# A change to a kernel

A Trainium2 kernel in Tile. Each change is traced through the code before it is run; then its result is given, and at the end why.

## The inputs

From the reference program:

~~~python
D_MODEL = 1024
BATCH = 1
SEQ = 1024
DEPTH = 1
FOX_HEAD_DIM = 64
FOX_HEADS = (D_MODEL // 2) // FOX_HEAD_DIM
FOX_WIDTH = FOX_HEADS * FOX_HEAD_DIM
RET_HEAD_DIM = 128
RET_HEADS = (D_MODEL - FOX_WIDTH) // RET_HEAD_DIM
RET_WIDTH = RET_HEADS * RET_HEAD_DIM
MIX_WIDTH = FOX_WIDTH + RET_WIDTH
D_FF = 256 * int(math.ceil(8 * D_MODEL / 3 / 256))
CONV_WIDTH = 3
Q_BLOCK = 128
RET_CHUNK = 128
ROPE_BASE = 10000.0
LN_EPS = 1e-5
GN_EPS = 1e-6
ALPHA = (2 * DEPTH) ** 0.25
BETA = (8 * DEPTH) ** -0.25
IN_SIZES = [FOX_WIDTH, FOX_WIDTH, FOX_WIDTH, FOX_HEADS,
            RET_WIDTH, RET_WIDTH, RET_WIDTH, RET_WIDTH]
IN_COLS = sum(IN_SIZES)
IN_SPLITS = [int(v) for v in np.cumsum(IN_SIZES)[:-1]]
kernel_name = "fox_retnet_hymba_deepnorm_adaln_layer"
_drawn_inputs = setup_inputs
def setup_inputs(seed: int = 0) -> dict:
    key = jax.random.key(seed)
    ks = jax.random.split(key, 16)
    f32 = jnp.float32
    x = jax.random.normal(ks[0], (BATCH, SEQ, D_MODEL), f32)
    c = jax.random.normal(ks[1], (BATCH, D_MODEL), f32)
    w_ada = jax.random.normal(ks[2], (DEPTH, D_MODEL, 6 * D_MODEL), f32) * D_MODEL ** -0.5
    b_ada = 0.01 * jax.random.normal(ks[3], (DEPTH, 6 * D_MODEL), f32)
    col_scale = np.ones((IN_COLS,), np.float32)
    fv0 = 2 * FOX_WIDTH
    col_scale[fv0:fv0 + FOX_WIDTH] = BETA
    rv0 = 3 * FOX_WIDTH + FOX_HEADS + 2 * RET_WIDTH
    col_scale[rv0:rv0 + RET_WIDTH] = BETA
    w_in = (jax.random.normal(ks[4], (DEPTH, D_MODEL, IN_COLS), f32)
            * D_MODEL ** -0.5 * jnp.asarray(col_scale))
    b_f = 2.0 + 0.1 * jax.random.normal(ks[5], (DEPTH, FOX_HEADS), f32)
    w_out = jax.random.normal(ks[6], (DEPTH, MIX_WIDTH, D_MODEL), f32) * MIX_WIDTH ** -0.5 * BETA
    ln1_g = 1.0 + 0.02 * jax.random.normal(ks[7], (DEPTH, D_MODEL), f32)
    ln1_b = 0.02 * jax.random.normal(ks[8], (DEPTH, D_MODEL), f32)
    w_up = jax.random.normal(ks[9], (DEPTH, D_MODEL, 2 * D_FF), f32) * D_MODEL ** -0.5 * BETA
    conv_w = jax.random.normal(ks[10], (DEPTH, CONV_WIDTH, 2 * D_FF), f32) * CONV_WIDTH ** -0.5
    conv_b = 0.02 * jax.random.normal(ks[11], (DEPTH, 2 * D_FF), f32)
    w_down = jax.random.normal(ks[12], (DEPTH, D_FF, D_MODEL), f32) * D_FF ** -0.5 * BETA
    ln2_g = 1.0 + 0.02 * jax.random.normal(ks[13], (DEPTH, D_MODEL), f32)
    ln2_b = 0.02 * jax.random.normal(ks[14], (DEPTH, D_MODEL), f32)
    return {"x": x, "c": c, "w_ada": w_ada, "b_ada": b_ada, "w_in": w_in,
            "b_f": b_f, "w_out": w_out, "ln1_g": ln1_g, "ln1_b": ln1_b,
            "w_up": w_up, "conv_w": conv_w, "conv_b": conv_b, "w_down": w_down,
            "ln2_g": ln2_g, "ln2_b": ln2_b}
def setup_inputs(seed=0):
    import zlib
    import numpy as np
    out = dict(_drawn_inputs(seed))
    spreads = {}
    factors = {'b_ada': 8.0,
     'b_f': 64.0,
     'ln1_g': 7.872,
     'ln1_b': 8.283,
     'conv_b': 8.0,
     'ln2_g': 7.517,
     'ln2_b': 7.871}
    for name, (base, spread) in spreads.items():
        noise = np.random.default_rng([zlib.crc32(name.encode()), seed]).standard_normal(out[name].shape)
        drawn = base * np.exp(spread * noise) if base else spread * noise
        out[name] = __import__('jax').numpy.asarray(drawn.astype(out[name].dtype))
    for name, factor in factors.items():
        out[name] = (out[name] * factor).astype(out[name].dtype)
    return out
~~~

## The kernel

This version passes the check below. Parts that the changes do not touch are left out, as marked.

~~~python
from contextlib import ExitStack
import concourse.bass as bass
import concourse.tile as tile
from concourse import mybir
from concourse.masks import make_identity
from concourse._compat import with_exitstack
F32 = mybir.dt.float32
F32R = mybir.dt.float32r
BF16 = mybir.dt.bfloat16
I32 = mybir.dt.int32
AF = mybir.ActivationFunctionType
ALU = mybir.AluOpType
P = 128
S = 1024
D = 1024
NT = S // P
ND = D // P
FH = 8
RH = 4
DFF = 2816
NFF = DFF // P
ALPHA = 2.0 ** 0.25
LN_EPS = 1e-5
GN_EPS = 1e-6
BIG = 1e30
# ... lines 26 to 50 left out
):
    nc = tc.nc
    PS = bass.MemoryType.PSUM
    cp = ctx.enter_context(tc.tile_pool(name="cp", bufs=1))
    sp = ctx.enter_context(tc.tile_pool(name="sp", bufs=1))
    dp = ctx.enter_context(tc.tile_pool(name="dp", bufs=1, space=bass.MemoryType.DRAM))
    NB = {"H": 16, "VM": 10, "R": 3, "X": 16, "S": 2, "T": 4}
    def slot(tag, shape, dtype, name):
        return sp.tile(shape, dtype, tag=tag, bufs=NB[tag], name=name)
    def tmp(shape, dtype, name):
        return sp.tile(shape, dtype, tag="T", bufs=4, name=name)
    def small(shape, name):
        return sp.tile(shape, F32, tag="s", bufs=24, name=name)
    def f(ap):
        return ap.bitcast(F32)
    ident = cp.tile([P, P], F32, tag="ident", name="ident")
    make_identity(nc, ident)
    identb = cp.tile([P, P], BF16, tag="identb", name="identb")
    nc.vector.tensor_copy(identb, ident)
    epsc = cp.tile([P, 1], F32, tag="epsc", name="epsc")
    nc.vector.memset(epsc, LN_EPS)
    ones = cp.tile([P, P], F32, tag="ones", name="ones")
    nc.vector.memset(ones, 1.0)
    maskb = cp.tile([P, P], BF16, tag="maskb", name="maskb")
# ... lines 75 to 79 left out
    tri = cp.tile([P, P], F32, tag="tri", name="tri")
# ... lines 81 to 85 left out
    cs = cp.tile([P, ND], F32, tag="cs", name="cs")
    nc.sync.dma_start(cs, cT)
    bcol = cp.tile([P, 4, ND], F32, tag="bcol", name="bcol")
    nc.sync.dma_start(bcol, b_cols)
    cse = small([P, ND], "cse")
    nc.scalar.activation(cse, cs, AF.Exp, scale=-1.0)
# ... lines 92 to 98 left out
    mod2 = cp.tile([P, 2, ND], F32, tag="mod2", name="mod2")
    g_row = cp.tile([P, D], F32, tag="g_row", name="g_row")
    def rsqrt(y, t, n, name):
        nc.vector.tensor_scalar(
            out=y.bitcast(I32), in0=t.bitcast(I32), scalar1=-0.5,
            scalar2=float(0x5F3759DF), op0=ALU.mult, op1=ALU.add,
        )
        w = small([P, n], f"w{name}")
        for _ in range(3):
            if n == 1:
                nc.vector.scalar_tensor_tensor(
                    out=w, in0=y, scalar=t, in1=y, op0=ALU.mult, op1=ALU.mult
                )
            else:
                nc.vector.tensor_tensor(out=w, in0=y, in1=y, op=ALU.mult)
                nc.vector.tensor_tensor(out=w, in0=w, in1=t, op=ALU.mult)
            nc.vector.tensor_scalar(
                out=w, in0=w, scalar1=-0.5, scalar2=1.5, op0=ALU.mult, op1=ALU.add
            )
            nc.vector.tensor_tensor(out=y, in0=y, in1=w, op=ALU.mult)
    ps = ctx.enter_context(tc.tile_pool(name="ps", bufs=1, space=PS))
    def bank2(name):
        return ps.tile([P, 1024], F32, tag="A", bufs=2, name=name)
    def bank(name):
        return ps.tile([P, 512], F32, tag="B", bufs=4, name=name)
    def bcast_rows(src, n):
        return bass.AP(tensor=src.tensor, offset=src.offset, ap=[[0, P], [1, n]])
    gates = dp.tile([2, D], F32, tag="gates", name="gates")
    def mod_part(m, k, st):
        if k == 0:
            st["acc"] = slot("VM", [P, D], F32, f"macc{m}")
        acc = st["acc"]
        a = st["a"]
        if k == 0:
            nc.vector.tensor_scalar(
                out=acc, in0=a, scalar1=cs[:, 0:1], scalar2=None, op0=ALU.mult
            )
        else:
            nc.vector.scalar_tensor_tensor(
                out=acc, in0=a, scalar=cs[:, k:k + 1], in1=acc,
                op0=ALU.mult, op1=ALU.add,
            )
    def mod_end(m, acc):
        if m < 2:
# ... lines 143 to 148 left out
            nc.vector.tensor_tensor(
                out=mod2[:, m, :], in0=pt[:, :ND], in1=bcol[:, 2 + m, :], op=ALU.add
            )
            return
        row = slot("R", [1, D], F32, f"grow{m}")
        nc.sync.dma_start(row, b_rows[m - 2:m - 1, :])
        for n in range(2):
            sl = slice(n * 512, (n + 1) * 512)
            pt = bank(f"mr{m}_{n}")
            nc.tensor.matmul(pt[0:1, :], ones[:, 0:1], acc[:, sl], start=True, stop=True)
            nc.vector.tensor_tensor(
                out=row[:, sl], in0=row[:, sl], in1=pt[0:1, :], op=ALU.add
            )
        nc.sync.dma_start(gates[m - 2:m - 1, :], row)
    hhi, hlo = [], []
    def ret_w(h, j, raw):
        tag = "X" if h % 2 == 0 else "VM"
        w = slot(tag, [P, 2, 512], F32R, f"wr{h}_{j}")
        nc.scalar.copy(w[:, 0, :], raw)
        eng = nc.vector if h == 1 else nc.gpsimd
        eng.tensor_tensor(out=w[:, 1, :], in0=raw, in1=f(w[:, 0, :]), op=ALU.subtract)
        return w
    def three(pt, ahi, alo, whi, wlo, start, stop):
        nc.tensor.matmul(pt, ahi, whi, start=start, stop=False)
        nc.tensor.matmul(pt, ahi, wlo, start=False, stop=False)
        nc.tensor.matmul(pt, alo, whi, start=False, stop=stop)
    blk = tc.block(name='r', schedule_with_timeline_sim=True)
    blk.__enter__()
    fa = [bank2(f"fa{i}") for i in range(2)]
    first = [fa[0][:, :512], fa[0][:, 512:], fa[1][:, :512], fa[1][:, 512:]]
    first += [bank(f"fb{i}") for i in range(3)]
    m1 = bank("m1")
    w0 = []
    mod1 = cp.tile([P, ND, 2], F32, tag="mod1", name="mod1")
    DIRECT = {0: 2, 1: 2}
    def h_slice(j):
        a = [slot("VM", [P, 4, 256], F32, f"ada1_{j}_{k}") for k in range(2)]
        for k in range(2):
            nc.sync.dma_start(a[k], ada1[j, :, 4 * k:4 * k + 4, :])
        xt = slot("X", [P, S], F32, f"xt{j}")
        nc.sync.dma_start(xt, xT[j * P:(j + 1) * P, :])
        raw = slot("R", [P, 512], F32, f"wrr0_{j}")
        nc.sync.dma_start(raw, w_ret[0, :, j, :])
        w0.append(ret_w(0, j, raw))
        acc = tmp([P, 256], F32, f"acc1_{j}")
        for k in range(ND - DIRECT.get(j, 0)):
            src = a[k // 4][:, k % 4, :]
            if k == 0:
                nc.vector.tensor_scalar(
                    out=acc, in0=src, scalar1=cs[:, 0:1], scalar2=None, op0=ALU.mult
                )
            else:
                nc.vector.scalar_tensor_tensor(
                    out=acc, in0=src, scalar=cs[:, k:k + 1], in1=acc,
                    op0=ALU.mult, op1=ALU.add,
                )
        return a, acc, xt
    def h_mod(j, a, acc, xt):
        pt = m1[:, 2 * j:2 * j + 2]
        for i in range(2):
# ... lines 209 to 223 left out
        sc, sh = mod1[:, j, 0:1], mod1[:, j, 1:2]
        nc.scalar.activation(hi, xt, AF.Identity, scale=sc, bias=sh)
        nc.scalar.activation(xt, xt, AF.Identity, scale=sc, bias=sh)
        nc.gpsimd.tensor_tensor(out=lo, in0=xt, in1=f(hi), op=ALU.subtract)
        hhi.append(hi)
        hlo.append(lo)
    hs = [h_slice(0), h_slice(1), h_slice(2)]
    h_mod(0, *hs[0])
    h_mod(1, *hs[1])
    for j in range(ND):
        if j + 3 < ND:
            hs.append(h_slice(j + 3))
        hi, lo = hhi[j], hlo[j]
        for c in range(7):
            if c == 3 and j + 2 < ND:
                h_mod(j + 2, *hs[j + 2])
            t = hi[:, c * P:(c + 1) * P]
            nc.tensor.matmul(first[c], t, w0[j][:, 0, :], start=(j == 0), stop=False)
            nc.tensor.matmul(first[c], t, w0[j][:, 1, :], start=False, stop=False)
        for c in range(7):
            nc.tensor.matmul(first[c], lo[:, c * P:(c + 1) * P], w0[j][:, 0, :],
                             start=False, stop=(j == ND - 1))
    tr = slot("S", [P, 2, NT, 64], F32, "trig")
    nc.sync.dma_start(tr, trig)
    dec = slot("S", [P, RH, P], F32, "dec")
    nc.sync.dma_start(dec, decay)
    rc = cp.tile([P, 3, RH], F32, tag="rc", name="rc")
    nc.sync.dma_start(rc, rcols)
    mixR = dp.tile([RH, P, S], F32, tag="mixR", name="mixR")
    def ret_load(h, j, ws):
        raw = slot("R", [P, 2, 512], F32, f"wrr{h}_{j}")
        nc.sync.dma_start(raw, w_ret[h, :, j:j + 2, :])
        ws.append(ret_w(h, j, raw[:, 0, :]))
        ws.append(ret_w(h, j + 1, raw[:, 1, :]))
    def ret_proj(h, c, ws, part, pt):
        if part == 0:
            pt = bank2(f"rp{h}_{c}")[:, :512]
        for j in range(4 * part, 4 * part + 4):
            three(pt, hhi[j][:, c * P:(c + 1) * P], hlo[j][:, c * P:(c + 1) * P],
                  ws[j][:, 0, :], ws[j][:, 1, :], j == 0, j == ND - 1)
        return pt
    def ret_evac(h, c, pt, st):
        row = st["st"][c // 2][:, c % 2, :]
        nc.scalar.copy(row, pt)
        qk = row[:, 0:256].rearrange("p (a b d) -> p a b d", a=2, b=2)
        cos = tr[:, 0, c, :]
        sb = tr[:, 1, c, :].unsqueeze(1).to_broadcast([P, 2, 64])
        t2 = tmp([P, 2, 2, 64], F32, f"rt{h}_{c}")
        nc.gpsimd.tensor_tensor(out=t2[:, :, 0, :], in0=qk[:, :, 1, :], in1=sb, op=ALU.mult)
        nc.gpsimd.tensor_tensor(out=t2[:, :, 1, :], in0=qk[:, :, 0, :], in1=sb, op=ALU.mult)
        nc.vector.tensor_tensor(
            out=qk, in0=qk, in1=cos.unsqueeze(1).unsqueeze(1).to_broadcast([P, 2, 2, 64]),
            op=ALU.mult,
        )
        nc.vector.tensor_tensor(
            out=qk[:, :, 0, :], in0=qk[:, :, 0, :], in1=t2[:, :, 0, :], op=ALU.subtract
        )
        nc.vector.tensor_tensor(
            out=qk[:, :, 1, :], in0=qk[:, :, 1, :], in1=t2[:, :, 1, :], op=ALU.add
        )
    def ret_a(h, c, st):
        row = st["st"][c // 2][:, c % 2, :]
        pq = bank(f"pq{h}_{c}")
        nc.tensor.transpose(pq[:, 0:128], row[:, 0:P], ident)
        nc.tensor.transpose(pq[:, 128:256], row[:, P:2 * P], ident)
        qkT = tmp([P, 256], F32, f"qkT{h}_{c}")
        nc.scalar.copy(qkT, pq[:, 0:256])
        st["qkT", c] = qkT
        if c < NT - 1:
            kz = sp.tile([P, P], F32, tag="kz", bufs=1, name=f"kz{h}_{c}")
            nc.vector.tensor_scalar(
                out=kz, in0=row[:, P:2 * P], scalar1=rc[:, 0, h:h + 1], scalar2=None,
                op0=ALU.mult,
            )
            st["kz"] = kz
    def ret_b(h, c, st):
        row = st["st"][c // 2][:, c % 2, :]
        qkT, v = st["qkT", c], row[:, 2 * P:3 * P]
        pS = bank(f"pS{h}_{c}")
        nc.tensor.matmul(pS[:, 0:128], qkT[:, 128:256], qkT[:, 0:128], start=True, stop=True)
        if c < NT - 1:
            nc.tensor.matmul(pS[:, 128:256], st["kz"], v, start=True, stop=True)
        sT = sp.tile([P, P], F32, tag="sT", bufs=1, name=f"sT{h}_{c}")
        nc.vector.tensor_tensor(out=sT, in0=pS[:, 0:128], in1=dec[:, h, :], op=ALU.mult)
        st["sT"] = sT
        if c < NT - 1:
            R = sp.tile([P, P], F32, tag="Rs", bufs=2, name=f"R{h}_{c}")
            if c == 0:
                nc.vector.tensor_copy(R, pS[:, 128:256])
            else:
                nc.vector.scalar_tensor_tensor(
                    out=R, in0=st["R"][-1], scalar=rc[:, 1, h:h + 1], in1=pS[:, 128:256],
                    op0=ALU.mult, op1=ALU.add,
                )
            st["R"].append(R)
    def ret_c(h, c, st):
        row = st["st"][c // 2][:, c % 2, :]
        q, k, v, g = (row[:, i * P:(i + 1) * P] for i in range(4))
        po = bank(f"po{h}_{c}")
        nc.tensor.matmul(po[:, 0:128], st["sT"], v, start=True, stop=(c == 0))
        if c > 0:
            nc.tensor.matmul(
                po[:, 0:128], st["qkT", c][:, 0:128], st["R"][c - 1], start=False, stop=True
            )
        bs = small([P, 6], f"bs{h}_{c}")
        nc.vector.bn_stats(out=bs, in_=po[:, 0:128])
        nc.scalar.copy(q, po[:, 0:128])
        nc.vector.bn_aggr(out=st["mv"][:, c, :], in_=bs)
        nc.scalar.activation(k, g, AF.Exp, scale=-1.0)
        nc.vector.tensor_scalar(out=k, in0=k, scalar1=1.0, scalar2=None, op0=ALU.add)
        nc.vector.reciprocal(k, k)
        nc.vector.tensor_tensor(out=g, in0=g, in1=k, op=ALU.mult)
    def ret_norm(h, st):
        t = small([P, NT], f"gt{h}")
        nc.vector.tensor_scalar(
            out=t, in0=st["mv"][:, :, 1], scalar1=rc[:, 2, h:h + 1], scalar2=None,
            op0=ALU.mult,
        )
        nc.vector.tensor_scalar(
            out=t, in0=t, scalar1=rc[:, 2, h:h + 1], scalar2=GN_EPS,
            op0=ALU.mult, op1=ALU.add,
        )
        r = small([P, NT], f"gr{h}")
        rsqrt(r, t, NT, f"g{h}")
        nc.vector.tensor_scalar(
            out=r, in0=r, scalar1=rc[:, 2, h:h + 1], scalar2=None, op0=ALU.mult
        )
        st["r"] = r
    def ret_gate(h, c, st):
        row = st["st"][c // 2][:, c % 2, :]
        o, g = row[:, 0:P], row[:, 3 * P:4 * P]
        nc.vector.tensor_scalar(
            out=o, in0=o, scalar1=st["mv"][:, c, 0:1], scalar2=st["r"][:, c:c + 1],
            op0=ALU.subtract, op1=ALU.mult,
        )
        nc.gpsimd.tensor_tensor(out=o, in0=o, in1=g, op=ALU.mult)
    def ret_out(h, half, st):
        pt = bank(f"py{h}_{half}")
        for i in range(4):
            c = half * 4 + i
            nc.tensor.transpose(
                pt[:, i * P:(i + 1) * P], st["st"][c // 2][:, c % 2, 0:P], ident
            )
        for q in range(2):
            yt = tmp([P, 256], F32, f"yt{h}_{half}_{q}")
            nc.scalar.copy(yt, pt[:, q * 256:(q + 1) * 256])
            s0 = half * 512 + q * 256
            nc.sync.dma_start(mixR[h, :, s0:s0 + 256], yt)
    wv = []
    def v_load(j):
        raw = slot("R", [P, 2, 520], F32, f"wvr{j}")
        nc.sync.dma_start(raw, w_v[:, j:j + 2, :])
        for i in range(2):
            w = slot("X", [P, 2, 520], F32R, f"wv{j + i}")
            nc.scalar.copy(w[:, 0, :], raw[:, i, :])
            nc.gpsimd.tensor_tensor(
                out=w[:, 1, :], in0=raw[:, i, :], in1=f(w[:, 0, :]), op=ALU.subtract
            )
            wv.append(w)
    sts = []
    def ret_state(h):
        sts.append({
            "st": [slot("X", [P, 2, 512], F32, f"rst{h}_{i}") for i in range(4)],
            "mv": sp.tile([P, NT, 2], F32, tag="mv", bufs=2, name=f"mv{h}"),
            "R": [],
        })
    mst = {}
    items = []
    OUT = {4: 0, 6: 1}
    for n in range(RH * NT):
        items.append((n, ret_a, n))
        if n > 0:
            items.append((n, ret_c, n - 1))
            c = n % NT
            if n >= NT:
                if c == 0:
                    items.append((n, ret_norm, n - 1))
                pair = range(2 * c - 2, 2 * c) if 1 <= c <= 4 else ()
                items += [(n, ret_gate, n - c - NT + k) for k in pair]
                if c in OUT:
                    items.append((n, ret_out, n - c - NT + OUT[c]))
        items.append((n, ret_b, n))
    last = RH * NT - 1
    head3 = last + 1 - NT
    items += [(last, ret_c, last), (last + 2, ret_norm, last)]
    items += [(last + 3 + k // 2, ret_gate, head3 + k) for k in range(NT)]
    items += [(last + 8, ret_out, head3), (last + 10, ret_out, head3 + 1)]
    def emit(m, count):
        if items and m - items[0][0] >= 2:
            count += 2
        while count > 0 and items and items[0][0] <= m:
            _, fn, n = items.pop(0)
            h, c = divmod(n, NT)
            if fn is ret_norm:
                fn(h, sts[h])
            elif fn in (ret_gate, ret_out):
                fn(h, c, sts[h])
            else:
                fn(h, c, sts[h])
                count -= 1
    def mod_load(n):
        m, k = divmod(n, ND)
        if m < 4:
            mst["next"] = slot("R", [P, D], F32, f"ada2_{m}_{k}")
            nc.sync.dma_start(mst["next"], ada2[m, k])
    def mod_piece(n):
        m, k = divmod(n, ND)
        if m < 4:
            mst["a"] = mst["next"]
            mod_load(n + 1)
            mod_part(m, k, mst)
            if k == ND - 1:
                mod_end(m, mst["acc"])
    ret_state(0)
    for c in range(7):
        ret_evac(0, c, first[c], sts[0])
    ws, nws = w0, []
    for j in range(0, ND, 2):
        ret_load(1, j, nws)
    mod_load(0)
    for m in range(NT - 1, RH * NT):
        h, c = divmod(m, NT)
        if c == 0:
            ret_state(h)
            ws, nws = nws, []
        pt = ret_proj(h, c, ws, 0, None)
        emit(m - 1, 2)
        ret_proj(h, c, ws, 1, pt)
        ret_evac(h, c, pt, sts[h])
        emit(m - 1, 1)
        if m >= NT:
            mod_piece(m - NT)
        if h > 0 and 3 <= c < 7:
            if h < RH - 1:
                ret_load(h + 1, 2 * (c - 3), nws)
            else:
                v_load(2 * (c - 3))
    blk.__exit__(None, None, None)
    def fox_w(h):
        raw = slot("R", [P, ND, P], F32, f"wqkr{h}")
        nc.sync.dma_start(raw, w_qk[h])
        whi = slot("X", [P, ND, P], F32R, f"wqh{h}")
        wlo = slot("X", [P, ND, P], F32R, f"wql{h}")
        nc.scalar.copy(whi, raw)
        for q in range(2):
            sl = slice(4 * q, 4 * q + 4)
            nc.vector.tensor_tensor(
                out=wlo[:, sl, :], in0=raw[:, sl, :], in1=f(whi[:, sl, :]), op=ALU.subtract
            )
        return whi, wlo
    bfb = cp.tile([P, FH], F32, tag="bfb", name="bfb")
    nc.sync.dma_start(bfb, bcast_rows(b_f, FH))
    L = cp.tile([P, NT, FH], F32, tag="L", name="L")
    V2 = [slot("VM", [P, NT, P], F32R, f"V2_{h}") for h in range(FH)]
    cum_d = dp.tile([64, P], F32, tag="cum_d", name="cum_d")
    def v_proj(c, n):
        n0, n1 = (0, 256) if n == 0 else (256, 520)
        pt = bank2(f"vp{c}_{n}") if c % 2 else bank(f"vp{c}_{n}")
        for j in range(ND):
            three(pt[:, :n1 - n0], hhi[j][:, c * P:(c + 1) * P],
                  hlo[j][:, c * P:(c + 1) * P],
                  wv[j][:, 0, n0:n1], wv[j][:, 1, n0:n1], j == 0, j == ND - 1)
        if n == 1:
            nc.vector.tensor_tensor(
                out=L[:, c, :], in0=pt[:, 256:264], in1=bfb, op=ALU.add
            )
        for i in range(4):
            h = 4 * n + i
            a, b = (0, 64) if h % 2 == 0 else (64, 0)
            nc.scalar.copy(V2[h][:, c, a:a + 64], pt[:, i * 64:(i + 1) * 64])
            nc.vector.tensor_tensor(
                out=V2[h][:, c, b:b + 64], in0=pt[:, i * 64:(i + 1) * 64],
                in1=f(V2[h][:, c, a:a + 64]), op=ALU.subtract,
            )
    def lt(name):
        return sp.tile([P, NT, FH], F32, tag="lt", bufs=4, name=name)
    def log_forget():
        e = lt("le")
        nc.scalar.activation(e, L, AF.Abs)
        nc.scalar.activation(e, e, AF.Exp, scale=-1.0)
        z = lt("lz")
        nc.vector.tensor_scalar(out=z, in0=e, scalar1=2.0, scalar2=None, op0=ALU.add)
        nc.vector.reciprocal(z, z)
        nc.vector.tensor_tensor(out=z, in0=z, in1=e, op=ALU.mult)
        z2 = lt("lz2")
        nc.vector.tensor_tensor(out=z2, in0=z, in1=z, op=ALU.mult)
        nc.vector.tensor_scalar(
            out=e, in0=z2, scalar1=1.0 / 17.0, scalar2=1.0 / 15.0, op0=ALU.mult, op1=ALU.add
        )
        for k in (13, 11, 9, 7, 5, 3, 1):
            nc.vector.tensor_tensor(out=e, in0=e, in1=z2, op=ALU.mult)
            nc.vector.tensor_scalar(
                out=e, in0=e, scalar1=1.0 / k, scalar2=None, op0=ALU.add
            )
        nc.vector.scalar_tensor_tensor(
            out=e, in0=e, scalar=2.0, in1=z, op0=ALU.mult, op1=ALU.mult
        )
        nc.vector.tensor_scalar(out=L, in0=L, scalar1=0.0, scalar2=None, op0=ALU.min)
        nc.vector.tensor_tensor(out=L, in0=L, in1=e, op=ALU.subtract)
        Lp = lt("lp")
        nc.vector.memset(Lp[:, 0, :], 0.0)
        for c in range(1, NT):
            nc.vector.tensor_tensor(
                out=Lp[:, c, :], in0=Lp[:, c - 1, :], in1=L[:, c - 1, :], op=ALU.add
            )
        return Lp
    def cum_forget(Lp):
        pc = bank("pcum")
        nc.tensor.matmul(pc[:, :64], tri, L.rearrange("p c h -> p (c h)"),
                         start=True, stop=False)
        nc.tensor.matmul(pc[:, :64], ones, Lp.rearrange("p c h -> p (c h)"),
                         start=False, stop=True)
        cum = lt("cum")
        cumr = cum.rearrange("p c h -> p (c h)").rearrange("p (h c) -> p h c", h=FH)
        nc.vector.tensor_copy(cumr, pc[:, :64].rearrange("p (c h) -> p h c", h=FH))
        return cum
    def cum_store(cum):
        pc = bank("pcumT")
        nc.tensor.transpose(pc[:64, :P], cum.rearrange("p c h -> p (c h)"), ident)
        cumT = tmp([64, P], F32, "cumT")
        nc.vector.tensor_copy(cumT, pc[:64, :P])
        nc.sync.dma_start(cum_d, cumT)
    for q in range(2 * NT):
        n, c = 1 - q // NT, q % NT
        v_proj(c, n)
        emit(RH * NT + q, 2)
        if q % 2 == 0:
            mod_piece(RH * NT - NT + q // 2)
        if q == 3:
            w = fox_w(0)
        if q == 9:
            Lp = log_forget()
        if q == 11:
            cum = cum_forget(Lp)
            nw = fox_w(1)
        if q == 12:
            cum_store(cum)
    mixF = {}
    def fox_alloc(h):
        t = {n: slot("X", [P, S], F32R, f"{n}{h}") for n in ("qh", "ql", "ks")}
        t["nb"] = slot("X" if h < 2 else "VM", [P, S], F32, f"nb{h}")
        nc.sync.dma_start(t["nb"], bass.AP(
            tensor=cum_d.tensor, offset=cum_d.offset + h * S, ap=[[0, P], [1, S]]))
        return t
    def fox_proj(h, w, T, t, part):
        whi, wlo = w
        qh, ql, ks = T["qh"], T["ql"], T["ks"]
        sl = slice(t * 512, (t + 1) * 512)
        if part == 0:
            T["pt"] = bank(f"qk{h}_{t}")
# ... lines 574 to 580 left out
        if part == 3:
            nc.scalar.activation(qh[:64, sl], pt[:64], AF.Copy, scale=-0.125)
            nc.scalar.copy(ks[:64, sl], pt[64:])
            nc.vector.scalar_tensor_tensor(
# ... lines 585 to 592 left out
    def fox_scores(h, i, T):
        qh, ql, ks, nb = T["qh"], T["ql"], T["ks"], T["nb"]
        span = (i + 1) * P
        tag = "S" if i % 2 == 0 else "R" if h < FH - 1 else "VM"
        Ssb = slot(tag, [P, S], F32, f"S{h}_{i}")
        cuts = [(0, min(max(span, 256), 512))]
        if span > 512:
            cuts.append((512, max(span, 768)))
        mn = small([P, 1], f"mn{h}_{i}")
        qs = slice(i * P, (i + 1) * P)
        pt = bank2(f"ps{h}_{i}")
        for k0, k1 in cuts:
            last = k0 <= i * P < k1
            nc.tensor.matmul(pt[:, k0:k1], qh[:, qs], ks[:, k0:k1], start=True, stop=False)
            nc.tensor.matmul(pt[:, k0:k1], ql[:, qs], ks[:, k0:k1],
                             start=False, stop=not last)
            if last:
                nc.tensor.matmul(pt[:, i * P:(i + 1) * P], identb, maskb,
                                 start=False, stop=True)
        nc.vector.tensor_tensor_reduce(
            out=Ssb[:, :span], in0=pt[:, :span], in1=nb[:, :span], scale=1.0, scalar=3e38,
            op0=ALU.add, op1=ALU.min, accum_out=mn,
        )
        den = small([P, 1], f"dn{h}_{i}")
        nc.scalar.activation(
            Ssb[:, :span], Ssb[:, :span], AF.Exp, scale=-1.0, bias=mn, accum_out=den,
        )
        nc.vector.reciprocal(den, den)
        nc.gpsimd.tensor_tensor(
            out=Ssb[:, :span], in0=Ssb[:, :span], in1=den.to_broadcast([P, span]),
# ... lines 623 to 625 left out
    PT = {}
    def fox_turn(h, i, Ssb):
        g, qo = divmod(i, 2)
        nkb = 2 * g + 2
        if qo == 0:
# ... lines 631 to 648 left out
    def fox_pv(h, g):
        odd = h % 2
        nkb = 2 * g + 2
        pts = PT.pop((h, g))
        pv = bank(f"pv{h}_{g}")
        for kb in range(nkb):
            for u in range(2):
                nc.tensor.matmul(
                    pv[:, :256], V2[h][:, kb, :], pts[kb // 4][u][:, kb % 4, :],
                    start=(kb == 0 and u == 0), stop=(kb == nkb - 1 and u == 1),
                )
        a, b = (0, 64) if not odd else (64, 0)
        dst = mixF[h // 4, g // 2][a:a + 64, (h // 2) % 2, (g % 2) * 256:(g % 2) * 256 + 256]
        nc.scalar.copy(dst, pv[b:b + 64, :256])
        nc.vector.tensor_tensor(out=dst, in0=pv[a:a + 64, :256], in1=dst, op=ALU.add)
    lnc = cp.tile([P, 2, ND], F32, tag="lnc", name="lnc")
    nc.sync.dma_start(lnc, ln1_cols)
    AB = cp.tile([P, 2, ND], F32, tag="AB", name="AB")
    nc.vector.tensor_tensor(out=AB, in0=lnc, in1=mod2[:, 0:1, :].to_broadcast([P, 2, ND]),
                            op=ALU.mult)
    nc.vector.tensor_tensor(out=AB[:, 1, :], in0=AB[:, 1, :], in1=mod2[:, 1, :], op=ALU.add)
    def ln_stats(acc, nm):
        bs = small([P, 2, 6], f"lbs{nm}")
        for n in range(2):
            nc.vector.bn_stats(out=bs[:, n, :], in_=acc[:, n * 512:(n + 1) * 512])
        mv = small([P, 2], f"lmv{nm}")
        nc.vector.bn_aggr(out=mv, in_=bs)
        r = small([P, 1], f"lr{nm}")
        nc.scalar.activation(r, mv[:, 1:2], AF.Sqrt, bias=epsc)
        nc.vector.reciprocal(r, r)
        return mv[:, 0:1], r
    def layer_norm_(acc, nm):
        mu, r = ln_stats(acc, nm)
        nb_ = small([P, 1], f"lnb{nm}")
        nc.vector.scalar_tensor_tensor(
            out=nb_, in0=mu, scalar=-1.0, in1=r, op0=ALU.mult, op1=ALU.mult
        )
        nc.scalar.activation(acc, acc, AF.Identity, scale=r, bias=nb_)
    accs = []
    h2 = {}
    lrow = {}
    def residual(i):
        if i % 4 == 0:
            for k in range(2):
                lrow[k] = slot("X" if i == 0 else "H", [P, D], F32, f"lrow{k}_{i}")
                nc.sync.dma_start(lrow[k], bcast_rows(ln_rows[k], D))
                nc.scalar.activation(lrow[k], lrow[k], AF.Copy, scale=ALPHA)
        nc.gpsimd.tensor_tensor(out=accs[i], in0=accs[i], in1=lrow[0], op=ALU.mult)
        nc.gpsimd.tensor_tensor(out=accs[i], in0=accs[i], in1=lrow[1], op=ALU.add)
    def h2_tiles(i):
        half, q0 = i // 4, (i % 4) * P
# ... lines 700 to 704 left out
        for q in range(2):
# ... lines 706 to 709 left out
            for jp in range(2 * q, 2 * q + 2):
                t_ = tmp([P, 2, P], F32, f"hf{i}_{jp}")
                for b in range(2):
                    j = 2 * jp + b
                    nc.scalar.activation(
                        t_[:, b, :], pt[:, (j % 4) * P:(j % 4 + 1) * P], AF.Identity,
                        scale=AB[:, 0, j:j + 1], bias=AB[:, 1, j:j + 1],
                    )
                dh = h2[jp, half, 0][:, :, q0:q0 + P]
# ... lines 719 to 723 left out
    def wo_load(m):
        wraw[m] = slot("X", [P, D], F32, f"wor{m}")
        nc.sync.dma_start(wraw[m], w_out[m * P:(m + 1) * P, :])
    def wo_split(m):
        raw = wraw[m]
        hi = slot("H", [P, D], F32R, f"woh{m}")
        lo = slot("H", [P, D], F32R, f"wol{m}")
        nc.scalar.copy(hi, raw)
        eng = nc.gpsimd if m in (1, 2, 3, 5) else nc.vector
        eng.tensor_tensor(out=lo, in0=raw, in1=f(hi), op=ALU.subtract)
        wo[m] = (hi, lo)
    sos, mxs, ops = {}, {}, {}
    def x_load(i):
        acc = slot("VM", [P, D], F32, f"acc{i}")
        nc.sync.dma_start(acc, x[i * P:(i + 1) * P, :])
        accs.append(acc)
    def op_load(i):
        so = slot("X" if i < 2 else "S", [P, S], F32, f"so{i}")
        sos[i] = so
        nc.sync.dma_start(
            so[:, 0:512].rearrange("p (h s) -> p h s", h=RH),
            mixR[:, :, i * P:(i + 1) * P].rearrange("h d s -> d h s"),
        )
# ... lines 747 to 760 left out
    def op_mm(i, m4):
        if m4 == 1:
            ops[i] = bank2(f"op{i}")
        s_ = mxs[i, m4]
        for n in range(2):
            sl = slice(n * 512, (n + 1) * 512)
            for m in range(4 * m4, 4 * m4 + 4):
                three(ops[i][:, sl], s_[:, 0, m % 4, :], s_[:, 1, m % 4, :],
                      wo[m][0][:, sl], wo[m][1][:, sl], m == 4, m == 3)
    def op_end(i):
        acc, t_ = accs[i], sos[i][:, 512:1024]
        for n in range(2):
            sl = slice(n * 512, (n + 1) * 512)
            nc.vector.tensor_tensor(out=t_, in0=ops[i][:, sl], in1=g_row[:, sl], op=ALU.mult)
            nc.vector.scalar_tensor_tensor(
                out=acc[:, sl], in0=acc[:, sl], scalar=ALPHA, in1=t_,
                op0=ALU.mult, op1=ALU.add,
            )
        layer_norm_(acc, f"a{i}")
    LAG = 3
    LOADS = {1: (4,), 2: (5, 6), 3: (7,), 4: (0,), 5: (1,), 6: (2,), 7: (3,)}
    SPLITS = {5: (4,), 6: (5,), 7: (6, 7), 8: (0, 1), 9: (2, 3)}
    T = {0: fox_alloc(0)}
# ... lines 784 to 787 left out
    def proj(h, i):
        if i < 3:
            fox_proj(h, w, T[h], 1, i + 1)
        elif h + 1 < FH:
            fox_proj(h + 1, w, T[h + 1], *divmod(i - 3, 4))
    for s_ in range(FH * NT + LAG + 1):
        h, i = divmod(s_, NT)
        if h < FH:
            if i == 0:
                if h % 4 == 0:
                    for half in range(2):
                        mixF[h // 4, half] = slot("VM", [P, 2, 512], F32, f"mixF{h // 4}_{half}")
            if i == 3:
                w = nw
                if h + 1 < FH:
                    T[h + 1] = fox_alloc(h + 1)
            if i >= 3:
                proj(h, i)
            Sb[s_] = fox_scores(h, i, T[h])
            if i == 4 and h + 2 < FH:
                nw = fox_w(h + 2)
        r = s_ - LAG - 1
        if r >= 0 and r % 2 == 1:
            fox_pv(r // NT, (r % NT) // 2)
        r = s_ - LAG
        if 0 <= r < FH * NT:
            fox_turn(r // NT, r % NT, Sb.pop(r))
        if h < FH and not (i >= 3):
            proj(h, i)
        if h == FH - 1 and i == 0:
            for q in range(2):
                op_load(q)
                op_split(q, 1)
            nc.sync.dma_start(g_row, bcast_rows(gates[0], D))
        if h == FH - 1:
            for m in LOADS.get(i, ()):
                wo_load(m)
            for m in SPLITS.get(i, ()):
                wo_split(m)
        if s_ == FH * NT:
            for m in SPLITS[8]:
                wo_split(m)
            for q in range(2):
                x_load(q)
            op_mm(0, 1)
        if s_ == FH * NT + 1:
            op_mm(1, 1)
            for m in SPLITS[9]:
# ... lines 836 to 848 left out
        if i > 0:
            h2_tiles(i - 1)
            if i - 1 < 4:
                residual(i - 1)
    def up_w(m, tag="R"):
        raw = slot(tag, [P, ND, P], F32, f"wur{m}")
        nc.sync.dma_start(raw, w_up[m])
        hi = slot("H", [P, ND, P], F32R, f"wuh{m}")
        lo = slot("H", [P, ND, P], F32R, f"wul{m}")
        nc.scalar.copy(hi, raw)
        nc.vector.tensor_tensor(out=lo, in0=raw, in1=f(hi), op=ALU.subtract)
        return hi, lo
    cw = cp.tile([P, 2 * NFF, 4], F32, tag="cw", name="cw")
    nc.sync.dma_start(cw, conv)
    def up_half(m, w, pt, t):
        whi, wlo = w
        o = pt[:, t * 512:(t + 1) * 512]
        for j in range(ND):
            hh = h2[j // 2, t, 0][:, j % 2, :]
            hl = h2[j // 2, t, 1][:, j % 2, :]
            nc.tensor.matmul(o, whi[:, j, :], hh, start=(j == 0), stop=False)
            nc.tensor.matmul(o, whi[:, j, :], hl, start=False, stop=False)
            nc.tensor.matmul(o, wlo[:, j, :], hh, start=False, stop=(j == ND - 1))
    def conv3(m, pt):
        y = slot("VM" if m < NFF else "S", [P, S], F32, f"y{m}")
        nc.scalar.activation(y, pt, AF.Identity, scale=cw[:, m, 2:3], bias=cw[:, m, 3:4])
        nc.vector.scalar_tensor_tensor(
            out=y[:, 1:], in0=pt[:, :S - 1], scalar=cw[:, m, 1:2], in1=y[:, 1:],
            op0=ALU.mult, op1=ALU.add,
        )
        nc.vector.scalar_tensor_tensor(
            out=y[:, 2:], in0=pt[:, :S - 2], scalar=cw[:, m, 0:1], in1=y[:, 2:],
            op0=ALU.mult, op1=ALU.add,
        )
        return y
    def up(ff):
        ys = []
        for u in range(2):
            m = u * NFF + ff
            pt = bank2(f"up{m}")
            for t in range(2):
                up_half(m, uw[ff][u], pt, t)
            ys.append(conv3(m, pt))
        return ys
    def geglu(ff, ya, yb):
        nc.scalar.activation(ya, ya, AF.Gelu)
        nc.vector.tensor_tensor(out=ya, in0=ya, in1=yb, op=ALU.mult)
        gh = slot("H", [P, S], F32R, f"gh{ff}")
        gl = slot("H", [P, S], F32R, f"gl{ff}")
        nc.scalar.copy(gh, ya)
        nc.vector.tensor_tensor(out=gl, in0=ya, in1=f(gh), op=ALU.subtract)
        gs[ff] = (gh, gl)
    def down_w(ff):
        tag = "X" if ff >= NFF - 3 else "H"
        raw = slot("R", [P, D], F32, f"wdr{ff}")
        nc.sync.dma_start(raw, w_down[ff * P:(ff + 1) * P, :])
        nc.gpsimd.tensor_tensor(out=raw, in0=raw, in1=g_row, op=ALU.mult)
        hi = slot(tag, [P, D], F32R, f"wdh{ff}")
        lo = slot(tag, [P, D], F32R, f"wdl{ff}")
        nc.scalar.copy(hi, raw)
        nc.vector.tensor_tensor(out=lo, in0=raw, in1=f(hi), op=ALU.subtract)
        wd[ff] = (hi, lo)
    def down_tile(i, ffs, sums=None):
        for n in range(2):
            sl = slice(n * 512, (n + 1) * 512)
            pt = bank(f"dn{i}_{n}_{ffs[0]}")
            for q, ff in enumerate(ffs):
                gh, gl = gs[ff]
                three(pt, gh[:, i * P:(i + 1) * P], gl[:, i * P:(i + 1) * P],
                      wd[ff][0][:, sl], wd[ff][1][:, sl], q == 0, q == len(ffs) - 1)
            if sums is None:
                nc.vector.tensor_tensor(
                    out=accs[i][:, sl], in0=accs[i][:, sl], in1=pt, op=ALU.add
                )
            else:
                nc.vector.tensor_tensor_reduce(
                    out=accs[i][:, sl], in0=accs[i][:, sl], in1=pt, scale=1.0,
                    scalar=(0.0 if n == 0 else sums[:, 0:1]), op0=ALU.add, op1=ALU.add,
                    accum_out=sums[:, n:n + 1],
                )
    def finish1(i):
        nmu = small([P, 1], f"fm{i}")
        nc.vector.tensor_scalar(
            out=nmu, in0=fin[i][:, 1:2], scalar1=-1.0 / D, scalar2=None, op0=ALU.mult
        )
        sq = slot("S", [P, D], F32, f"fsq{i}")
        ss = small([P, 1], f"fs{i}")
        nc.scalar.activation(sq, accs[i], AF.Square, bias=nmu, accum_out=ss)
        nc.scalar.activation(ss, ss, AF.Sqrt, scale=1.0 / D, bias=epsc)
# ... lines 938 to 965 left out
    def up_w2(ff):
        if ff < NFF:
            uw[ff] = (up_w(ff), up_w(NFF + ff))
# ... lines 969 to 973 left out
    def up_step(ff):
        ys = up(ff)
        up_w2(ff + 1)
        geglu(ff, *ys)
# ... lines 978 to 1020 left out
    rc = np.stack([zeta, gch, xi], axis=1)
    return trig.astype(f32), dec.astype(f32), rc.astype(f32)
def kernel(**inputs):
# ... lines 1024 to 1032 left out
    trig, dec, rc = _tables()
# ... lines 1034 to 1060 left out
    for name, v in arrs.items():
        v = np.ascontiguousarray(v)
        arrays[f"in_{name}_dram"] = v
        args.append(nc.dram_tensor(f"in_{name}_dram", v.shape, mybir.dt.from_np(v.dtype), kind="ExternalInput").ap())
    args.append(nc.dram_tensor("out_0_dram", (S, D), F32, kind="ExternalOutput").ap())
# ... lines 1066 to 1070 left out
~~~

## The check

Each version is built for the chip and then run in the instruction-level simulator with its race detector on. The run must end, and the outputs must be finite and agree with the reference within bounds. A version can fail by a data race, a semaphore race, a deadlock, NaN or inf, wrong values, a read of memory that it has not written, or a refusal by the build. The simulator fills memory that was never written with NaN and refuses most reads of bytes that still belong to an earlier tile. Tile gives a tile its slot at its first write; tiles of one tag take their slots in the order in which the code first writes them, while other ready work may be reordered; a deadlock over slots is found when the kernel is built.

## Change 1, to the kernel above

~~~diff
--- before.py
+++ after.py
@@ -185,7 +185,7 @@
         a = [slot("VM", [P, 4, 256], F32, f"ada1_{j}_{k}") for k in range(2)]
         for k in range(2):
             nc.sync.dma_start(a[k], ada1[j, :, 4 * k:4 * k + 4, :])
-        xt = slot("X", [P, S], F32, f"xt{j}")
+        xt = slot("VM" if j < 6 else "S", [P, S], F32, f"xt{j}")
         nc.sync.dma_start(xt, xT[j * P:(j + 1) * P, :])
         raw = slot("R", [P, 512], F32, f"wrr0_{j}")
         nc.sync.dma_start(raw, w_ret[0, :, j, :])
@@ -249,6 +249,12 @@
     nc.sync.dma_start(dec, decay)
     rc = cp.tile([P, 3, RH], F32, tag="rc", name="rc")
     nc.sync.dma_start(rc, rcols)
+    bfb = cp.tile([P, FH], F32, tag="bfb", name="bfb")
+    nc.sync.dma_start(bfb, bcast_rows(b_f, FH))
+    lnc = cp.tile([P, 2, ND], F32, tag="lnc", name="lnc")
+    nc.sync.dma_start(lnc, ln1_cols)
+    cw = cp.tile([P, 2 * NFF, 4], F32, tag="cw", name="cw")
+    nc.sync.dma_start(cw, conv)
     mixR = dp.tile([RH, P, S], F32, tag="mixR", name="mixR")
     def ret_load(h, j, ws):
         raw = slot("R", [P, 2, 512], F32, f"wrr{h}_{j}")
@@ -290,7 +296,7 @@
         nc.scalar.copy(qkT, pq[:, 0:256])
         st["qkT", c] = qkT
         if c < NT - 1:
-            kz = sp.tile([P, P], F32, tag="kz", bufs=1, name=f"kz{h}_{c}")
+            kz = sp.tile([P, P], F32, tag="kz", bufs=2, name=f"kz{h}_{c}")
             nc.vector.tensor_scalar(
                 out=kz, in0=row[:, P:2 * P], scalar1=rc[:, 0, h:h + 1], scalar2=None,
                 op0=ALU.mult,
@@ -303,11 +309,11 @@
         nc.tensor.matmul(pS[:, 0:128], qkT[:, 128:256], qkT[:, 0:128], start=True, stop=True)
         if c < NT - 1:
             nc.tensor.matmul(pS[:, 128:256], st["kz"], v, start=True, stop=True)
-        sT = sp.tile([P, P], F32, tag="sT", bufs=1, name=f"sT{h}_{c}")
+        sT = sp.tile([P, P], F32, tag="sT", bufs=2, name=f"sT{h}_{c}")
         nc.vector.tensor_tensor(out=sT, in0=pS[:, 0:128], in1=dec[:, h, :], op=ALU.mult)
         st["sT"] = sT
         if c < NT - 1:
-            R = sp.tile([P, P], F32, tag="Rs", bufs=2, name=f"R{h}_{c}")
+            R = sp.tile([P, P], F32, tag="Rs", bufs=3, name=f"R{h}_{c}")
             if c == 0:
                 nc.vector.tensor_copy(R, pS[:, 128:256])
             else:
@@ -318,7 +324,7 @@
             st["R"].append(R)
     def ret_c(h, c, st):
         row = st["st"][c // 2][:, c % 2, :]
-        q, k, v, g = (row[:, i * P:(i + 1) * P] for i in range(4))
+        q, v = row[:, 0:P], row[:, 2 * P:3 * P]
         po = bank(f"po{h}_{c}")
         nc.tensor.matmul(po[:, 0:128], st["sT"], v, start=True, stop=(c == 0))
         if c > 0:
@@ -329,6 +335,9 @@
         nc.vector.bn_stats(out=bs, in_=po[:, 0:128])
         nc.scalar.copy(q, po[:, 0:128])
         nc.vector.bn_aggr(out=st["mv"][:, c, :], in_=bs)
+    def ret_swish(h, c, st):
+        row = st["st"][c // 2][:, c % 2, :]
+        k, g = row[:, P:2 * P], row[:, 3 * P:4 * P]
         nc.scalar.activation(k, g, AF.Exp, scale=-1.0)
         nc.vector.tensor_scalar(out=k, in0=k, scalar1=1.0, scalar2=None, op0=ALU.add)
         nc.vector.reciprocal(k, k)
@@ -388,39 +397,35 @@
             "R": [],
         })
     mst = {}
-    items = []
-    OUT = {4: 0, 6: 1}
+    A0, N0, O0, O1 = 3, 5, 7, 11
+    todo, ends = {}, {}
+    def at(t, fn, h, c):
+        todo.setdefault(t, []).append((fn, h, c))
     for n in range(RH * NT):
-        items.append((n, ret_a, n))
-        if n > 0:
-            items.append((n, ret_c, n - 1))
-            c = n % NT
-            if n >= NT:
-                if c == 0:
-                    items.append((n, ret_norm, n - 1))
-                pair = range(2 * c - 2, 2 * c) if 1 <= c <= 4 else ()
-                items += [(n, ret_gate, n - c - NT + k) for k in pair]
-                if c in OUT:
-                    items.append((n, ret_out, n - c - NT + OUT[c]))
-        items.append((n, ret_b, n))
-    last = RH * NT - 1
-    head3 = last + 1 - NT
-    items += [(last, ret_c, last), (last + 2, ret_norm, last)]
-    items += [(last + 3 + k // 2, ret_gate, head3 + k) for k in range(NT)]
-    items += [(last + 8, ret_out, head3), (last + 10, ret_out, head3 + 1)]
-    def emit(m, count):
-        if items and m - items[0][0] >= 2:
-            count += 2
-        while count > 0 and items and items[0][0] <= m:
-            _, fn, n = items.pop(0)
-            h, c = divmod(n, NT)
-            if fn is ret_norm:
+        h, c = divmod(n, NT)
+        ta = max(2 * n + A0, 2 * NT - 2 + n)
+        late = ta == 2 * n + A0
+        tb = ta + 1
+        t_c = tb + (2 if late else 1)
+        at(t_c, ret_c, h, c)
+        ends[h] = t_c
+        at(tb, ret_b, h, c)
+        at(ta, ret_a, h, c)
+        at(t_c + 1, ret_swish, h, c)
+    for h in range(RH):
+        t = max(2 * NT * (h + 1) + N0, ends[h] + 1)
+        at(t, ret_norm, h, None)
+        for c in range(NT):
+            at(t + 1 + c, ret_gate, h, c)
+        at(t + O0, ret_out, h, 0)
+        at(t + O1, ret_out, h, 1)
+    RANK = (ret_c, ret_b, ret_a, ret_swish, ret_norm, ret_gate, ret_out)
+    def emit(t):
+        for fn, h, c in sorted(todo.pop(t, []), key=lambda e: RANK.index(e[0])):
+            if c is None:
                 fn(h, sts[h])
-            elif fn in (ret_gate, ret_out):
-                fn(h, c, sts[h])
             else:
                 fn(h, c, sts[h])
-                count -= 1
     def mod_load(n):
         m, k = divmod(n, ND)
         if m < 4:
@@ -447,10 +452,10 @@
             ret_state(h)
             ws, nws = nws, []
         pt = ret_proj(h, c, ws, 0, None)
-        emit(m - 1, 2)
+        emit(2 * m)
         ret_proj(h, c, ws, 1, pt)
         ret_evac(h, c, pt, sts[h])
-        emit(m - 1, 1)
+        emit(2 * m + 1)
         if m >= NT:
             mod_piece(m - NT)
         if h > 0 and 3 <= c < 7:
@@ -471,8 +476,6 @@
                 out=wlo[:, sl, :], in0=raw[:, sl, :], in1=f(whi[:, sl, :]), op=ALU.subtract
             )
         return whi, wlo
-    bfb = cp.tile([P, FH], F32, tag="bfb", name="bfb")
-    nc.sync.dma_start(bfb, bcast_rows(b_f, FH))
     L = cp.tile([P, NT, FH], F32, tag="L", name="L")
     V2 = [slot("VM", [P, NT, P], F32R, f"V2_{h}") for h in range(FH)]
     cum_d = dp.tile([64, P], F32, tag="cum_d", name="cum_d")
@@ -546,7 +549,7 @@
     for q in range(2 * NT):
         n, c = 1 - q // NT, q % NT
         v_proj(c, n)
-        emit(RH * NT + q, 2)
+        emit(2 * RH * NT + q)
         if q % 2 == 0:
             mod_piece(RH * NT - NT + q // 2)
         if q == 3:
@@ -661,8 +664,6 @@
         dst = mixF[h // 4, g // 2][a:a + 64, (h // 2) % 2, (g % 2) * 256:(g % 2) * 256 + 256]
         nc.scalar.copy(dst, pv[b:b + 64, :256])
         nc.vector.tensor_tensor(out=dst, in0=pv[a:a + 64, :256], in1=dst, op=ALU.add)
-    lnc = cp.tile([P, 2, ND], F32, tag="lnc", name="lnc")
-    nc.sync.dma_start(lnc, ln1_cols)
     AB = cp.tile([P, 2, ND], F32, tag="AB", name="AB")
     nc.vector.tensor_tensor(out=AB, in0=lnc, in1=mod2[:, 0:1, :].to_broadcast([P, 2, ND]),
                             op=ALU.mult)
@@ -858,8 +859,6 @@
         nc.scalar.copy(hi, raw)
         nc.vector.tensor_tensor(out=lo, in0=raw, in1=f(hi), op=ALU.subtract)
         return hi, lo
-    cw = cp.tile([P, 2 * NFF, 4], F32, tag="cw", name="cw")
-    nc.sync.dma_start(cw, conv)
     def up_half(m, w, pt, t):
         whi, wlo = w
         o = pt[:, t * 512:(t + 1) * 512]
~~~

### Trace

1. The hunks, in order.
- `h_slice`: `xt` moves from tag X to VM (j<6) or S (j=6,7); 4096 B per partition.
- The `bfb`, `lnc`, `cw` loads (pool `cp`, sync queue) move up behind the `rc` load.
- `kz` and `sT` go from 1 to 2 buffers, `Rs` from 2 to 3.
- `ret_c` keeps `q`, `v`; the Exp, add, reciprocal, multiply on `k`, `g` become `ret_swish`.
- `items` and its `emit` give way to `todo`, keyed by tick and sorted by `RANK`.
- The head loop calls `emit(2 * m)` and `emit(2 * m + 1)`.
- The old `bfb` load is removed.
- The V loop calls `emit(2 * RH * NT + q)`.
- The old `lnc` and `cw` loads are removed.

2. Can VM (10 slots) hold `xt`? Each `h_slice` writes two `a` tiles and one `xt`. Slices 0 to 2 take at most 9 slots. `h_mod(0)` and `h_mod(1)` are traced next, and after them the 6 of slices 0 and 1 are free. Trip j=0 adds slice 3 (at most 6 live), and `h_mod(2)` follows at c=3. Trip j=2 adds slice 5 beside slice 4. The peak for these slices in program order is at most 9. The last printed reader of `xt` is `nc.gpsimd.tensor_tensor(out=lo, in0=xt, ...)`; part of `h_mod` is left out.

3. Tag S has 2 slots: `xt6`, `xt7`, then `tr`, `dec`. `h_mod(7)` is traced at j=5, before the `tr` load, and reads neither `tr` nor `dec`. The waits run one way, so no cycle forms. `tr` is 2·8·64·4 = 4096 B, equal to `xt`.

4. Moved loads. Each has its own `cp` tag. They may queue behind `tr` and `dec`, but their readers (`v_proj`, `AB`, `conv3`) come far later, and each DMA write precedes the first read under the same name.

5. Space, in bytes per partition, printed tiles only. H 65536, VM 40960, R 3·4160 = 12480, X 16·4160 = 66560, S 8192, T 4096: 197824. Tag `s` 24·64 = 1536, `mv` 128, `lt` 1024, `kz` 1024, `sT` 1024, `Rs` 1536: 6272. Pool `cp` is about 7648 (`g_row` 4096, `cw` 704, three of 512, three of 256, the rest small). Total about 211744. The Trainium skill, "SBUF — State Buffer", gives roughly 208 KiB usable, 212992 B. The margin is near 1.2 KiB, the growth 1536 B. Left-out lines may allocate more, so a refusal stays possible but is not shown.

6. Ticks. `ta = max(2n+3, 14+n)`.
- n=0: a 14, b 15, c 16, swish 17.
- n=7: a 21, b 22, c 23, swish 24.
- n=10: a 24, b 25, c 26.
- n=11: 25 = 25, so `late`; a 25, b 26, c 28.
- n=12: a 27, b 28, c 30.
- n=31: a 65, b 66, c 68, swish 69.
The first call is `emit(14)` at m=7, which matches the lowest tick. Chunk n is evacuated before `emit(2n+1)`, and `ta` ≥ 2n+3, so `ret_a` reads a rotated row; chunks 0 to 6 are evacuated before the loop.

7. Is `st["kz"]` replaced too early? In the early phase `ret_a(n+1)` and `ret_b(n)` share tick 15+n, and `RANK` puts `ret_b` first. In the late phase they are 2n+5 and 2n+4. The right tile is read both ways.

8. `st["sT"]`: `ret_c(n)` and `ret_b(n+1)` share a tick (16+n early, 2n+6 late, 28 for n=11), and `ret_c` ranks first. `st["R"][c - 1]` is read by `ret_c(c)` while R[c] is live; 3 slots cover it.

9. `ret_swish` overwrites `k`. Its readers, the transpose and the `kz` multiply, sit in `ret_a`, at least three ticks earlier, and Tile orders the write behind them. Engines and operands are those of the old lines, all SBUF.

10. Norm, gate, out. `t = max(16(h+1)+5, ends[h]+1)`.
- h=0: max(21, 24) = 24; gates 25 to 32; out 31 and 35.
- h=1: 37; gates 38 to 45; out 44 and 48.
- h=2: 53; out 60 and 64.
- h=3: max(69, 69) = 69; gates 70 to 77; out 76 and 80.
Half 0 needs gates 0 to 3 (t+1 to t+4, before t+7). Half 1 needs gate 7 (t+8, before t+11). The last swish falls at t or earlier, ahead of every gate. `mv` has 2 buffers: `mv0` is last read at 32 and `mv2` first written at 38; `mv1` at 45 and `mv3` at 54.

11. X slots (16) under the later release. At m=14: `rst0` 4, `rst1` 4, head 2 weights 8, exactly 16. `rst2_0` is first written at m=16, after tick 31 frees `rst0_0` and `rst0_1`. `rst2_1` takes the second at m=18; `rst2_2` at m=20 follows tick 35. At m=29: 4+3+6 = 13. At q=3: `rst3` 4, `wv` 8, `fox_w(0)` 2; q=11 adds 2 for 16. The count never passes 16. Tag T holds two `qkT` plus one passing `t2`, `yt` or `cumT`, within 4. Each B bank is written and drained inside one function.

12. Is every tick emitted? The head loop covers 14 to 63. The V loop runs `q` over `range(2 * NT)`, so `emit(64 + q)` covers 64 to 79. Step 10 placed `at(t + O1, ret_out, 3, 1)` at 69+11 = 80. No printed call reaches 80, and the diff adds none; an untouched call would still pass two arguments to a one-argument function. The old code placed this item at `last + 10` = 41 with calls up to 47. The entry stays in `todo` with no error, and its two transfers, `mixR[h, :, s0:s0 + 256]` with h=3, s0 = 512 and 768, are never traced.

13. The consequence. `op_load(i)` reads `mixR[:, :, i * P:(i + 1) * P]` over all four heads. The printed calls are i=0,1, whose columns 0 to 255 are written. The calls for the later tiles and `op_split` are left out; `op_end` reads `sos[i]`, which only `op_load` sets in the printed code, and the output has 8 row tiles. For i=4 to 7 the read covers columns 512 to 1023 of head 3. No earlier tile owns those bytes of `mixR`, so the stale-tile refusal does not apply. They hold the NaN fill. Other writes to `mixR` exist, so the build can order the read. On them depend `so`, then `op_mm`, `acc`, the layer norm, and rows 512 to 1023 of the output.

14. Weighing. Slot use, dictionary order and the moved loads close. The space total is tight and would be met first if hidden tiles use the margin, but that is only possible. The dropped tick 80 is certain on every schedule. It may be reported as a read of unwritten memory, but with never-written DRAM filled with NaN and no earlier owner, the likelier first report is NaN arriving through `op_load` at i=4. The forecast is a failure by NaN.

Verdict before the run: it produces NaN or inf (chance of passing: 3 in 100).

### Result

The version produced NaN or inf.

~~~text
NonfiniteError: mixR_523 has 16384 nan elements, 25%
~~~

## Trying a fix

Step 12 found this: tick 80 is never emitted. As step 13 describes, reading `mixR[:, :, i * P:(i + 1) * P]` covers 4·128·128 = 65536 elements; head 3's missing share is 16384, the message's 25%. The repair must emit tick 80; one further call leaves every other tick alone.

~~~diff
--- before.py
+++ after.py
@@ -562,4 +562,5 @@
         if q == 12:
             cum_store(cum)
+    emit(2 * RH * NT + 2 * NT)
     mixF = {}
     def fox_alloc(h):
~~~

The added call traces `ret_out(3, 1)` at tick 80, after gate 7 at tick 77 and before any `op_load`, so both missing transfers are written. It adds one B bank and two T tiles, all drained inside the function, and no SBUF space. It precedes `fox_alloc(0)`, so the last `rst3` X slots can be released in order. The left risk is a fault after the first NaN, such as in the moved `cw` load, and it looks small. Chance of passing: 93 in 100.

The patched version passed the check.

The run confirms that tick 80 was the fault: with it emitted, the stores are traced and the outputs agree. The patched version was not run on a chip. It cures the fault, adds no other order and gives up no part of the change. "The repair must emit tick 80" is too strict: `O1 = 10` would put the item on tick 79, after gate 7 at 77 (not run). The code still has no test for entries left in `todo`.

## Why change 1 failed

The deciding rule comes from the new `emit` itself: `todo.pop(t, [])` takes one exact tick, and nothing looks at what is left over. An item past the last call is therefore dropped with no error, and the simulator's NaN fill shows the bytes that its stores should have written.

Before the change, `items[0][0] <= m` let any later call pick up an item that was due; the count per call was used up only by `ret_a`, `ret_b` and `ret_c` items.

A chip would be harmed too, since the code omits the stores and rows 512 to 1023 would use leftover DRAM contents (not run).

The trace in hindsight. The forecast was right, and by the real cause. Step 12 decided it, setting tick 80 from step 10 against the last emitted tick, 79; step 13 tied the missing stores to the `op_load` read. One sentence of step 11 is false as written: not every B bank is written and drained inside one function, since the three `fb` banks of `first` are written in the `j` loop and drained by `ret_evac`; this did not bear on the failure. Step 13 rested on left-out `op_load` calls for i=4 to 7, and its path through `op_mm` to the output was not run, since the failing run stopped at `mixR`. Steps 2 and 5 rested partly on left-out lines. The first result settles that doubt, since the kernel built, so space and slots sufficed. The patched version passed with the slots, buffer counts and moved loads of the change all kept, so none of them hid a second fault that the check finds.

To carry over. When a draining work queue is replaced by a table keyed by exact tick, compare the ticks scheduled, the smallest and the largest among them, with the ticks that the emitting calls reach; an item on a tick that no call emits is dropped silently, and the readers of its output show what goes unwritten.
